# A change to a kernel

A Trainium2 kernel in Tile. Each change is traced through the code before it is run; then its result is given, and at the end why.

## The inputs

From the reference program:

~~~python
D_MODEL = 1024
BATCH = 1
SEQ = 512
DEPTH = 1
SSD_EXPAND = 2
SSD_D_INNER = SSD_EXPAND * D_MODEL
SSD_HEAD_DIM = 64
SSD_N_HEADS = SSD_D_INNER // SSD_HEAD_DIM
SSD_N_GROUPS = 4
SSD_HEADS_PER_GROUP = SSD_N_HEADS // SSD_N_GROUPS
SSD_D_STATE = 128
SSD_CONV_WIDTH = 4
SSD_CHUNK = 128
SSD_CONV_DIM = SSD_D_INNER + 2 * SSD_N_GROUPS * SSD_D_STATE
DT_MIN = 1e-3
DT_MAX = 1e-1
SC_WIDTH = D_MODEL
SC_CONV_WIDTH = 3
N_BRANCHES = 2
D_FF = 2816
FFN_CONV_WIDTH = 3
EPS = 1e-6
IN_SPLIT_SIZES = (SSD_D_INNER, SSD_CONV_DIM, SSD_N_HEADS,
                  SC_WIDTH, SC_WIDTH, SC_WIDTH, N_BRANCHES * D_MODEL)
D_IN_PROJ = sum(IN_SPLIT_SIZES)
HEAD_DIM = 64
MIX_WIDTH = D_MODEL
FOURIER_WIDTH = MIX_WIDTH // 2
ATTN_WIDTH = MIX_WIDTH - FOURIER_WIDTH
N_FOURIER_GROUPS = FOURIER_WIDTH // HEAD_DIM
N_SLOTS = ATTN_WIDTH // HEAD_DIM
DILATED_CONFIGS = ((128, 1), (512, 4), (2048, 16))
N_CFG = len(DILATED_CONFIGS)
N_ATTN_HEADS = N_SLOTS * N_CFG
NORM_EPS = 1e-6
def setup_inputs(seed=0):
    out = dict(first_inputs(seed))
    for name, value in second_inputs(seed + 1).items():
        if name != "x":
            out[name + "_2"] = value
    return out
def setup_inputs(seed=0):
    import zlib
    import numpy as np
    out = dict(_drawn_inputs(seed))
    spreads = {}
    factors = {'mix_post_g': 3.247,
     'ssd_conv_b': 8.0,
     'ssd_d': 4.335,
     'ssd_norm_g': 5.893,
     'ffn_pre_g': 2.853,
     'ffn_post_g': 3.795,
     'ffn_conv_b': 6.899,
     'norm_w_2': 6.819,
     'q_norm_w_2': 8.0,
     'k_norm_w_2': 8.0}
    for name, (base, spread) in spreads.items():
        noise = np.random.default_rng([zlib.crc32(name.encode()), seed]).standard_normal(out[name].shape)
        drawn = base * np.exp(spread * noise) if base else spread * noise
        out[name] = __import__('jax').numpy.asarray(drawn.astype(out[name].dtype))
    for name, factor in factors.items():
        out[name] = (out[name] * factor).astype(out[name].dtype)
    return out
~~~

## The kernel

This version passes the check below. Parts that the changes do not touch are left out, as marked.

~~~python
from contextlib import ExitStack
import concourse.bass as bass
import concourse.tile as tile
from concourse import mybir
from concourse._compat import with_exitstack
F32 = mybir.dt.float32
F32R = mybir.dt.float32r
I32 = mybir.dt.int32
AF = mybir.ActivationFunctionType
ALU = mybir.AluOpType
AX = mybir.AxisListType
S = 512
D = 1024
EPS = 1e-6
DI = 2048
NH = 32
DFF = 2816
KFF = DFF // 128
O_XBC = 2048
O_DT = 5120
O_SC = 5152
O_GT = 8224
@with_exitstack
def hybrid_fourier_attention_kernel(ctx: ExitStack, tc: tile.TileContext, A: dict, out: bass.AP):
# ... lines 25 to 28 left out
    cst = ctx.enter_context(tc.tile_pool(name="cst", bufs=1))
    wp = ctx.enter_context(tc.tile_pool(name="wp", bufs=2))
    hp = ctx.enter_context(tc.tile_pool(name="hp", bufs=1))
    pp = ctx.enter_context(tc.tile_pool(name="pp", bufs=2, space=bass.MemoryType.PSUM))
    sp = ctx.enter_context(tc.tile_pool(name="sp", bufs=4))
    def psum(tag):
        return pp.tile([128, 512], F32, tag=tag, bufs=4 if tag == "mm" else 2, name=tag)
    def mm(ps, l, r, start, stop):
        nc.tensor.matmul(ps, l, r, start=start, stop=stop)
    def mm3(ps, a, b, start=True, stop=True):
        mm(ps, a[0], b[0], start, False)
        mm(ps, a[0], b[1], False, False)
        mm(ps, a[1], b[0], False, stop)
    def act(o, i, f=AF.Copy, **kw):
        return nc.scalar.activation(out=o, in_=i, func=f, **kw)
    def tt(o, a, b, op):
        return nc.vector.tensor_tensor(out=o, in0=a, in1=b, op=op)
    def ts(o, a, s1, op0, s2=None, op1=None):
        if op1 is None:
            nc.vector.tensor_scalar(out=o, in0=a, scalar1=s1, scalar2=None, op0=op0)
        else:
            nc.vector.tensor_scalar(out=o, in0=a, scalar1=s1, scalar2=s2, op0=op0, op1=op1)
    def stt(o, a, s, b, op0, op1):
        nc.vector.scalar_tensor_tensor(out=o, in0=a, scalar=s, in1=b, op0=op0, op1=op1)
    MUL, ADD, SUB = ALU.mult, ALU.add, ALU.subtract
    ALL = slice(None)
    def split(src, h, l, scale=None):
        if scale is None:
            return act(h, src), tt(l, src, h.bitcast(F32), SUB)
        else:
            act(h, src, scale=scale)
            stt(l, src, scale, h.bitcast(F32), MUL, SUB)
    def cut(p, *ix):
        return tuple(t[ix] for t in p)
    def pair(pool, shape, tag, bufs=1):
        return (pool.tile(shape, F32R, tag=tag + "h", name=tag + "h", bufs=bufs),
                pool.tile(shape, F32R, tag=tag + "l", name=tag + "l", bufs=bufs))
    def rsqrt(v, w):
        t = lambda nm, dt=F32: sp.tile([128, w], dt, tag=f"rs_{nm}{w}", name=nm, bufs=4 if w == 1 else 1)
        y0 = t("y0", I32)
        ts(y0, v.bitcast(I32), -0.5, MUL, float(0x5F3759DF), ADD)
        y = y0.bitcast(F32)
        for last in (False, True):
            a, z, p = t("a"), t("z"), t("p")
            if w == 1:
                stt(z, y, v, y, MUL, MUL)
            else:
                tt(a, y, y, MUL)
                tt(z, a, v, MUL)
            yn = t("y1" if last else "ym")
            if last:
                ts(p, z, -0.5, MUL, 1.5, ADD)
                tt(yn, p, y, MUL)
            else:
                r = t("r")
                ts(p, z, 0.375, MUL, -1.25, ADD)
                tt(r, p, z, MUL)
                stt(yn, r, 1.875, y, ADD, MUL)
            y = yn
        return y
    def rrms(ss, n, w):
        v = sp.tile([128, w], F32, tag=f"rs_v{w}", name="v", bufs=4 if w == 1 else 1)
        ts(v, ss, 1.0 / n, MUL, EPS, ADD)
        return rsqrt(v, w)
    def rrms2(sa, sb):
        t = lambda nm: sp.tile([128, 1], F32, tag=f"rr_{nm}", name=nm)
        v, q, y, z, p, r = (t(n) for n in "vqyzpr")
        if sa is None:
            e = eps
        else:
            e = t("e")
            ts(e, sa, D * EPS, ADD)
        act(q, sb, AF.Sqrt, bias=e)
        tt(v, sb, e, ADD)
        nc.vector.reciprocal(out=y, in_=q)
        stt(z, y, v, y, MUL, MUL)
        ts(p, z, -0.5 * D ** 0.5, MUL, 1.5 * D ** 0.5, ADD)
        tt(r, p, y, MUL)
        return r
    def wraw(w, c0, nc_, k0, nk):
        raw = wp.tile([128, nk, nc_], F32, tag="wr", name="wr")
        nc.sync.dma_start(
            out=raw, in_=w[k0 * 128:(k0 + nk) * 128, c0:c0 + nc_].rearrange("(k p) c -> p k c", p=128))
        return raw
    def wsub(raw):
        sh = [128, raw.shape[1], raw.shape[2]]
        h = wp.tile(sh, F32R, tag="wh", name="wh", bufs=4)
        l = wp.tile(sh, F32R, tag="wl", name="wl", bufs=4)
        split(raw, h, l)
        return (h, l)
    def proj_n(ps, wc, hT, sl=ALL, k0=0):
        nk = wc[0].shape[1]
        for k in range(nk):
            mm3(ps, cut(wc, ALL, k), cut(hT, ALL, k0 + k, sl), k == 0, k == nk - 1)
    def units_n(w, c0, n, hT, fin, k0=0, nk=8, l0=0, tag="mm"):
        box = {}
        per = min(2048 // (nk * 128), n)
        def unit(i):
            if i % per == 0:
                box["raw"] = wraw(w, c0 + i * 128, min(per, n - i) * 128, k0, nk)
            o = (i % per) * 128
            wc = wsub(box["raw"][:, :, o:o + 128])
            ps = psum(tag)
            proj_n(ps, wc, hT, k0=l0)
            fin(i, ps)
        return [lambda i=i: unit(i) for i in range(n)]
    def units_s(w, c0, lhs, fin, first=None, late=None):
        box = {}
        wd = 256 if first else 512
        per = 1024 // wd
        def unit(o, st):
            if st == 0 and o == 0 and first:
                box["w"] = first
            elif st == 0:
                raws = [wraw(w, c0 + o, wd, k0, 2 * per) for k0 in range(0, 8, 2 * per)]
                with after(late):
                    box["w"] = [wsub(r[:, i:i + per]) for r in raws for i in (0, per)]
            ps = psum("mm")
            for k in range(8):
                mm3(ps[:, 0:wd], cut(lhs, ALL, k, slice(st * 128, st * 128 + 128)), cut(box["w"][k // per], ALL, k % per),
                    k == 0, k == 7)
            fin(slice(o, o + wd), st, ps[:, 0:wd])
        return [lambda o=o, st=st: unit(o, st) for o in range(0, 512, wd) for st in range(4)]
    def after(ins):
        stack = ExitStack()
        for i in ins or []:
            stack.enter_context(tc.issue_after(i))
        return stack
    def weave(main, side):
        done = 0
        for i, m in enumerate(main):
            m()
            upto = (i + 1) * len(side) // len(main)
            while done < upto:
                side[done]()
                done += 1
        for f in side[done:]:
            f()
    ident = cst.tile([128, 128], F32, name="ident")
    ones = cst.tile([128, 128], F32, name="ones")
    nc.vector.memset(ones, 1.0)
    eps = cst.tile([128, 1], F32, name="eps")
    nc.vector.memset(eps, D * EPS)
    NCA, NCB, NCC, NCD = 120, 120, 88, 88
    cols = cst.tile([128, NCA + NCB + NCC + NCD], F32, name="cols")
    def v128(ap):
        return ap.rearrange("(t p) -> t p", p=128)
    def load_cols(parts, c0, n):
        st = sp.tile([128, 128], F32, tag="colst", name="colst", bufs=2)
        r = 0
        for ap, cnt in parts:
            nc.sync.dma_start(out=st[r:r + cnt, :], in_=ap)
            r += cnt
        def put():
            ps = psum("tr")
            nc.tensor.transpose(ps[:, 0:n], st[0:n, :], ident[0:n, 0:n])
            nc.vector.tensor_copy(cols[:, c0:c0 + n], ps[:, 0:n])
        return put
    C_MG, C_AB, C_SCW, C_SG, C_QW, C_KW = 0, 8, 56, 80, 96, 108
    C_CW = NCA
    C_CB = C_CW + 96
    C_FW = NCA + NCB
    C_FW2 = NCA + NCB + NCC
    C_FB = C_FW2 + 44
    def col(i, n=1):
        return cols[:, i:i + n]
    hT = (hp.tile([128, 8, S], F32R, tag="hh", name="hh"), hp.tile([128, 8, S], F32R, tag="hl", name="hl"))
    c_col = cst.tile([128, 8], F32, name="c_col")
    sds = ExitStack()
    sd = sds.enter_context(tc.tile_pool(name="sd", bufs=1))
    start = ExitStack()
    s0 = start.enter_context(tc.tile_pool(name="s0", bufs=1))
    crow = s0.tile([8, 128], F32, name="crow")
    xt = [s0.tile([128, D], F32, tag=f"x{st}", name=f"x{st}") for st in range(4)]
    sc_segs = [O_SC + D, O_SC + 2 * D, O_SC]
    raw_a, raw_w = {}, {}
    def load_x(st):
        nc.sync.dma_start(out=xt[st], in_=x_d[st * 128:(st + 1) * 128, :])
    def load_ada(k):
        t = raw_a[k] = s0.tile([128, 8, 256], F32, tag="adar", name="adar", bufs=3)
        for i, c0 in ((0, D), (1, 0)):
            nc.sync.dma_start(
                out=t[:, :, i * 128:(i + 1) * 128],
                in_=ada_w[:, c0 + k * 128:c0 + (k + 1) * 128].rearrange("(k p) c -> p k c", p=128))
    def load_w0(k):
        t = raw_w[k] = s0.tile([128, 768], F32, tag="w0r", name="w0r", bufs=3)
        for i, c0 in enumerate(sc_segs):
            nc.sync.dma_start(out=t[:, i * 256:(i + 1) * 256], in_=w_in[k * 128:(k + 1) * 128, c0:c0 + 256])
    def norm_x(st):
        sq = s0.tile([128, D], F32, tag="sq", name="sq")
        ss = sp.tile([128, 1], F32, tag="ss", name="ss")
        act(sq, xt[st], AF.Square, accum_out=ss)
        return rrms2(None, ss)
    def ada_sum(k):
        accs = [s0.tile([128, 256], F32, tag=f"ada{i}", name=f"acc{i}", bufs=2) for i in range(2)]
        for j in range(8):
            a = accs[j % 2]
            if j < 2:
                ts(a, raw_a[k][:, j, :], c_col[:, j:j + 1], MUL)
            else:
                stt(a, raw_a[k][:, j, :], c_col[:, j:j + 1], a, MUL, ADD)
        tt(accs[0], accs[0], accs[1], ADD)
        return accs[0]
    ab1 = sp.tile([128, 8], F32, tag="ab1", name="ab1", bufs=1)
    pss = [psum("mm") for _ in range(4)] + [psum("aux") for _ in range(2)]
    mod = sp.tile([128, 16], F32, tag="mod", name="mod", bufs=1)
    w0, pts = [], {}
    def split_w0(k):
        wc = pair(s0, [128, 768], "w0", 3)
        act(wc[0], raw_w[k])
        nc.gpsimd.tensor_tensor(out=wc[1], in0=raw_w[k], in1=wc[0].bitcast(F32), op=SUB)
        w0.append(wc)
    def turn_x(k, sts=range(4)):
        if k not in pts:
            pts[k] = psum("tr")
        for st in sts:
            nc.tensor.transpose(pts[k][:, st * 128:(st + 1) * 128], xt[st][:, k * 128:(k + 1) * 128], ident)
    def mod_k(k, acc):
        ps = psum("tr")
        for i in range(2):
            mm(ps[:, i:i + 1], acc[:, i * 128:(i + 1) * 128], ones[:, 0:1], True, True)
        ts(mod[:, 2 * k:2 * k + 1], ps[:, 0:1], ab1[:, k:k + 1], ADD, col(C_MG + k), MUL)
        tt(mod[:, 2 * k + 1:2 * k + 2], ps[:, 1:2], col(C_AB + k), ADD)
    def h_k(k):
        sb = dict(scale=mod[:, 2 * k:2 * k + 1], bias=mod[:, 2 * k + 1:2 * k + 2])
        pt = pts.pop(k)
        act(hT[0][:, k, :], pt, AF.Identity, **sb)
        hf = s0.tile([128, S], F32, tag="hf", name="hf", bufs=2)
        act(hf, pt, AF.Identity, **sb)
        return lambda: tt(hT[1][:, k, :], hf, hT[0][:, k, :].bitcast(F32), SUB)
    with tc.manual_schedule(engines={mybir.EngineType.DVE, mybir.EngineType.Activation}):
        nc.sync.dma_start(out=crow, in_=A["c"].rearrange("o (t p) -> (o t) p", p=128))
        nc.sync.dma_start(out=ident, in_=A["ident"])
        for st in range(2):
            load_x(st)
        load_ada(0)
        load_x(2)
        put = load_cols(
            [(v128(A["mix_pre_g"][0]), 8), (v128(A["ada_b"][0]), 48),
             (A["sc_conv_w"][0].rearrange("k (t p) -> (k t) p", p=128), 24),
             (v128(A["ssd_norm_g"][0]), 16), (A["q_norm_w_2"].rearrange("(t h) d -> t (h d)", h=2), 12),
             (A["k_norm_w_2"].rearrange("(t h) d -> t (h d)", h=2), 12)], 0, NCA)
        load_x(3)
        load_w0(0)
        load_ada(1)
        load_w0(1)
        cps = psum("tr")
        nc.tensor.transpose(cps[:, 0:8], crow, ident[0:8, 0:8])
        act(c_col, cps[:, 0:8], AF.Silu)
        r = [norm_x(st) for st in range(2)]
        for st in range(2):
            act(xt[st], xt[st], scale=r[st])
        turn_x(0, (0, 1))
        acc = ada_sum(0)
        r = norm_x(2)
        ts(xt[2], xt[2], r, MUL)
        put()
        ts(ab1, col(C_AB + 8, 8), 1.0, ADD)
        mod_k(0, acc)
        r = norm_x(3)
        ts(xt[3][:, 0:256], xt[3][:, 0:256], r, MUL)
        turn_x(0, (2, 3))
        split_w0(0)
        low = h_k(0)
        act(xt[3][:, 256:], xt[3][:, 256:], scale=r)
        acc = ada_sum(1)
        low()
        split_w0(1)
        turn_x(1)
        mod_k(1, acc)
        h_k(1)()
    def next_k(k):
        load_ada(k)
        load_w0(k)
        split_w0(k)
        turn_x(k)
        mod_k(k, ada_sum(k))
        h_k(k)()
    def proj_k(k):
        for i, ps in enumerate(pss):
            mm3(ps, cut(w0[k], ALL, slice(i * 128, i * 128 + 128)), cut(hT, ALL, k), k == 0, k == 7)
    for k in range(8):
        if k < 6:
            next_k(k + 2)
        proj_k(k)
    start.close()
    scs = ExitStack()
    scp = scs.enter_context(tc.tile_pool(name="scp", bufs=2, side="right", reuse_waits="tile"))
    scT = pair(scp, [128, 8, S], "scT")
    load_cols([(A["ssd_conv_w"][0].rearrange("k (t p) -> (k t) p", p=128), 96), (v128(A["ssd_conv_b"][0]), 24)],
              NCA, NCB)()
    load_cols([(A["ffn_conv_w"][0, 0:2].rearrange("k (t p) -> (k t) p", p=128), 88)], NCA + NCB, NCC)()
    load_cols([(v128(A["ffn_conv_w"][0, 2]), 44), (v128(A["ffn_conv_b"][0]), 44)], NCA + NCB + NCC, NCD)()
    ymix_d = tc.dram_tile([D, S], F32, name="ymix_d")
    gate_d = tc.dram_tile([D, S], F32, name="gate_d")
    mod_d = tc.dram_tile([4, D], F32, name="mod_d")
    arow_d = tc.dram_tile([1, 128 * 128], F32, name="arow_d")
    def sc_tile(j, cs, ph, pb):
        t = scp.tile([128, S], F32, tag="sct", name="sct")
        tt(t, ph, cs, MUL)
        a = scp.tile([128, S], F32, tag="sca", name="sca")
        act(a, t, scale=col(C_SCW + 16 + j))
        stt(a[:, 1:], t[:, :S - 1], col(C_SCW + 8 + j), a[:, 1:], MUL, ADD)
        stt(a[:, 2:], t[:, :S - 2], col(C_SCW + j), a[:, 2:], MUL, ADD)
        tt(a, pb, a, MUL)
        split(a, scT[0][:, j, :], scT[1][:, j, :])
    def sc_evac(pc):
        cs = scp.tile([128, S], F32, tag="cs", name="cs", bufs=3)
        act(cs, pc)
        return cs
    for j in range(2):
        sc_tile(j, sc_evac(pss[j]), pss[2 + j], pss[4 + j])
    main = []
    box = {}
    for jp in range(1, 4):
        def fc(i, ps):
            box["c", i] = sc_evac(ps)
        def fh(i, ps):
            box["h", i] = ps
        def fb(i, ps, jp=jp):
            sc_tile(jp * 2 + i, box["c", i], box["h", i], ps)
        main += units_n(w_in, O_SC + D + jp * 256, 2, hT, fc)
        main += units_n(w_in, O_SC + 2 * D + jp * 256, 2, hT, fh)
        main += units_n(w_in, O_SC + jp * 256, 2, hT, fb)
    for jp in range(4):
        def fg(i, ps):
            t2 = scp.tile([128, S], F32, tag="cs", name="t2", bufs=3)
            act(t2, ps, AF.Tanh, scale=0.5)
            box["g", i] = t2
        def fy(i, ps, jp=jp):
            ym = scp.tile([128, S], F32, tag="sct", name="ym")
            stt(ym, box["g", i], 1.0, ps, ADD, MUL)
            r0 = (jp * 2 + i) * 128
            nc.sync.dma_start(out=ymix_d[r0:r0 + 128, :], in_=ym)
        main += units_n(w_in, O_GT + D + jp * 256, 2, hT, fg)
        main += units_n(A["w_sc_out"][0], jp * 256, 2, scT, fy)
    adas = ExitStack()
    adp = adas.enter_context(tc.tile_pool(name="adp", bufs=1, reuse_waits="tile"))
    one_r = adp.tile([128, 1], F32R, name="one_r")
    act(one_r, ones[:, 0:1])
    def ada_row(r, part, half, gain, one):
        c0 = part * D + half * 512
        sl = slice(half * 512, half * 512 + 512)
        acc = adp.tile([128, 512], F32, tag="ada", name="acc1", bufs=2)
        for k0 in (0, 4):
            raw = adp.tile([128, 4, 512], F32, tag="adr", name="adr", bufs=2)
            nc.sync.dma_start(
                out=raw, in_=ada_w[k0 * 128:(k0 + 4) * 128, c0:c0 + 512].rearrange("(k p) c -> p k c", p=128))
            for k in range(4):
                if k0 + k == 0:
                    ts(acc, raw[:, 0, :], c_col[:, 0:1], MUL)
                else:
                    stt(acc, raw[:, k, :], c_col[:, k0 + k:k0 + k + 1], acc, MUL, ADD)
        row = adp.tile([1, 2, 512], F32, tag="row", name="row")
        nc.sync.dma_start(out=row[:, 0, :], in_=A["ada_b"][:, c0:c0 + 512])
        if gain is not None:
            nc.sync.dma_start(out=row[:, 1, :], in_=gain[:, sl])
        ps = psum("aux")
        parts = pair(adp, [128, 512], "ads")
        split(acc, *parts)
        for i in range(2):
            mm(ps[0:1, :], one_r, parts[i], i == 0, i == 1)
        tt(row[:, 0, :], ps[0:1, :], row[:, 0, :], ADD)
        if gain is not None:
            stt(row[:, 0, :], row[:, 0, :], 1.0 if one else 0.0, row[:, 1, :], ADD, MUL)
        nc.sync.dma_start(out=mod_d[r:r + 1, sl], in_=row[:, 0, :])
    side = []
    for r, (part, gain, one) in enumerate(
            ((2, A["mix_post_g"], False), (3, None, False), (4, A["ffn_pre_g"], True), (5, A["ffn_post_g"], False))):
        for half in range(2):
            side.append(lambda r=r, part=part, half=half, gain=gain, one=one: ada_row(r, part, half, gain, one))
    triu = sd.tile([128, 128], F32, name="triu")
    dbc = sd.tile([128, NH], F32, name="dbc")
    N1 = lambda nm: sd.tile([128, 128], F32, name=nm)
    dt, acs, dcs, eac, cdk = (N1(n) for n in ("dt", "acs", "dcs", "eac", "cdk"))
    def dt_all(i, pdt):
        dtp = adp
        nc.sync.dma_start(out=triu, in_=A["triu"])
        nc.sync.dma_start(out=dbc, in_=A["ssd_d"].broadcast_to([128, NH]))
        dtb = dtp.tile([32, 1], F32, name="dtb")
        nc.sync.dma_start(out=dtb, in_=A["ssd_dt_bias"].rearrange("o h -> h o"))
        alog = dtp.tile([128, NH], F32, name="alog")
        nc.sync.dma_start(out=alog, in_=A["ssd_a_log"].broadcast_to([128, NH]))
        dtT = dtp.tile([32, S], F32, name="dtT")
        ts(dtT, pdt[0:32, :], dtb, ADD)
        pt = psum("tr")
        for c in range(4):
            nc.tensor.transpose(pt[:, c * 32:(c + 1) * 32], dtT[:, c * 128:(c + 1) * 128], ident[0:32, 0:32])
        ptv = pt[:, 0:128]
        N2 = lambda nm: dtp.tile([128, 128], F32, name=nm)
        rl, nx, e, den, tq, t2, pl, adt, arow, alast = (
            N2(n) for n in ("rl", "nx", "sp_e", "den", "tq", "tq2", "pl", "adt", "arow", "alast"))
        ts(rl, ptv, 0.0, ALU.max)
        ts(nx, ptv, 0.0, ALU.min)
        stt(nx, nx, 2.0, ptv, MUL, SUB)
        act(e, nx, AF.Exp)
        ts(den, e, 2.0, ADD)
        nc.vector.reciprocal(out=den, in_=den)
        tt(tq, e, den, MUL)
        tt(t2, tq, tq, MUL)
        ts(pl, t2, 1.0 / 17, MUL, 1.0 / 15, ADD)
        for n in (13, 11, 9, 7, 5, 3, 1):
            tt(pl, pl, t2, MUL)
            ts(pl, pl, 1.0 / n, ADD)
        tt(pl, pl, tq, MUL)
        stt(dt, pl, 2.0, rl, MUL, ADD)
        ea = dtp.tile([128, NH], F32, name="ea")
        act(ea, alog, AF.Exp)
        v3 = lambda t: t.rearrange("p (c h) -> p c h", c=4)
        tt(v3(adt), v3(dt), ea.unsqueeze(1).to_broadcast([128, 4, NH]), MUL)
        ts(adt, adt, -1.0, MUL)
        pa = psum("tr")
        mm(pa[:, 0:128], triu, adt, True, True)
        mm(pa[:, 128:256], ones, adt, True, True)
        mm(pa[:, 256:384], adt, triu, True, True)
        nc.vector.tensor_copy(acs, pa[:, 0:128])
        nc.vector.tensor_copy(alast, pa[:, 128:256])
        nc.vector.tensor_copy(arow, pa[:, 256:384])
        nc.sync.dma_start(out=arow_d.rearrange("o (r l) -> (o r) l", l=128), in_=arow)
        tt(dcs, alast, acs, SUB)
        act(dcs, dcs, AF.Exp)
        act(eac, acs, AF.Exp)
        act(cdk, alast, AF.Exp)
    main += units_n(w_in, O_DT, 1, hT, dt_all)
    weave(main[:6], [])
    weave(main[6:-3], side)
    for f in main[-3:]:
        f()
    scs.close()
    adas.close()
    acc_s = ExitStack()
    accp = acc_s.enter_context(tc.tile_pool(name="accp", bufs=1, side="right", reuse_waits="tile"))
    yacc = accp.tile([128, 8, S], F32, name="yacc")
    ssd = ExitStack()
    s1 = ssd.enter_context(tc.tile_pool(name="s1", bufs=1, reuse_waits="tile"))
    def hb(t, c, g):
        return t[:, c * 32 + g * 8:c * 32 + g * 8 + 8].unsqueeze(2).to_broadcast([128, 8, 64])
    def h8(t):
        return t.rearrange("p (h d) -> p h d", h=8)
    def conv_silu(ps, t, a):
        act(a, ps, AF.Identity, scale=col(C_CW + 72 + t), bias=col(C_CB + t))
        for j in (1, 2, 3):
            stt(a[:, j:], ps[:, :S - j], col(C_CW + (3 - j) * 24 + t), a[:, j:], MUL, ADD)
        act(a, a, AF.Silu)
        return a
    def transposes(src):
        ps = psum("tr")
        for c in range(4):
            nc.tensor.transpose(ps[:, c * 128:(c + 1) * 128], src[:, c * 128:(c + 1) * 128], ident)
        return ps
    G = [dict() for _ in range(4)]
    def xs_units(g):
        def fin(i, ps):
            if i == 0:
                G[g]["xs"] = s1.tile([128, 4, 512], F32, tag="xs", name="xs", bufs=2)
            a = conv_silu(ps, g * 4 + i, s1.tile([128, S], F32, tag="cv", name="cv", bufs=3))
            act(G[g]["xs"][:, :, i * 128:(i + 1) * 128], transposes(a).rearrange("p (c n) -> p c n", c=4))
        return units_n(w_in, O_XBC + g * 512, 4, hT, fin)
    def bc_units(g):
        def fb(i, ps):
            bT = conv_silu(ps, 16 + g, s1.tile([128, S], F32, tag="bT", name="bT", bufs=2))
            G[g]["B"] = bT
            G[g]["Bn"] = pair(s1, [128, S], "Bn")
            split(transposes(bT), *G[g]["Bn"])
        def fc(i, ps):
            G[g]["C"] = conv_silu(ps, 20 + g, s1.tile([128, S], F32, tag="cT", name="cT", bufs=1))
            G[g]["Cp"] = pair(s1, [128, S], "Cp")
            split(G[g]["C"], *G[g]["Cp"])
        return units_n(w_in, O_XBC + DI + g * 128, 1, hT, fb) + units_n(w_in, O_XBC + DI + 512 + g * 128, 1, hT, fc)
    def z_units(g):
        def fin(sl, st, ps):
            z = s1.tile([128, 512], F32, tag="z", name="z", bufs=5)
            act(z, ps, AF.Silu)
            G[g].setdefault("z", []).append(z)
        return units_s(w_in, g * 512, hT, fin)
    def ssd_steps(g):
        q = G[g]
        st_ = {}
        def scores():
            ps = psum("aux")
            for c in range(4):
                sl = slice(c * 128, (c + 1) * 128)
                mm(ps[:, sl], q["B"][:, sl], q["C"][:, sl], True, True)
            q["scm"] = s1.tile([128, 4, 128], F32, tag="scm", name="scm")
            tt(q["scm"], ps.rearrange("p (c l) -> p c l", c=4), triu.unsqueeze(1).to_broadcast([128, 4, 128]), MUL)
            q["ss"] = sp.tile([128, 4], F32, tag="ss4", name="ss4", bufs=2)
        def prep(c):
            m = s1.tile([128, 8, 128], F32, tag="m", name="m", bufs=2)
            r0 = (c * 32 + g * 8) * 128
            nc.sync.dma_start(out=m.rearrange("p h l -> p (h l)"), in_=arow_d[:, r0:r0 + 1024].broadcast_to([128, 1024]))
            for h in range(8):
                ci = c * 32 + g * 8 + h
                ts(m[:, h, :], m[:, h, :], acs[:, ci:ci + 1], SUB, 0.0, ALU.min)
            act(m, m, AF.Exp)
            tt(m, m, q["scm"][:, c, :].unsqueeze(1).to_broadcast([128, 8, 128]), MUL)
            xd = s1.tile([128, 512], F32, tag="xd", name="xd", bufs=2)
            tt(h8(xd), h8(q["xs"][:, c, :]), hb(dt, c, g), MUL)
            st_[c] = m, xd
        def states(c):
            xdd = s1.tile([128, 512], F32, tag="xdd", name="xdd")
# ... lines 529 to 533 left out
            new = s1.tile([128, 512], F32, tag="state", name="state", bufs=2)
# ... lines 535 to 542 left out
        def out_y(c):
# ... lines 544 to 548 left out
            y = s1.tile([128, 512], F32, tag="y", name="y", bufs=2)
            tt(h8(y), h8(q["xs"][:, c, :]), dbc[:, g * 8:g * 8 + 8].unsqueeze(2).to_broadcast([128, 8, 64]), MUL)
            tt(y, yd, y, ADD)
            if c:
                yo = psum("aux")
                mm3(yo, cut(q["Cp"], ALL, slice(c * 128, (c + 1) * 128)), st_["sp"])
                yt = s1.tile([128, 512], F32, tag="yt", name="yt")
# ... lines 556 to 561 left out
        def norm():
            r = rrms(q["ss"], 512, 4)
            for c in range(4):
                ts(q["z"][c], q["z"][c], r[:, c:c + 1], MUL)
            q["yT"] = pair(accp, [128, 4, S], "yT")
        def out_t(i):
            pt = psum("tr")
            for c in range(4):
                nc.tensor.transpose(pt[:, c * 128:(c + 1) * 128], q["z"][c][:, i * 128:(i + 1) * 128], ident)
            split(pt, q["yT"][0][:, i, :], q["yT"][1][:, i, :], col(C_SG + g * 4 + i))
# ... lines 572 to 580 left out
        def fin(n, ps):
            if g == 0:
                act(yacc[:, n, :], ps)
            else:
                tt(yacc[:, n, :], ps, yacc[:, n, :], ADD)
        box = {}
        def unit(n):
            if n % 4 == 0:
                box["raw"] = wraw(A["w_ssd_out"][0], n * 128, 512, g * 4, 4)
            if n % 2 == 0:
                o = (n % 4) * 128
                box["w"] = wsub(box["raw"][:, :, o:o + 256])
            ps = psum("mm")
            for k in range(4):
                mm3(ps, cut(box["w"], ALL, k, slice((n % 2) * 128, (n % 2) * 128 + 128)), cut(G[g]["yT"], ALL, k),
                    k == 0, k == 3)
            fin(n, ps)
        return [lambda n=n: unit(n) for n in range(8)]
    def gate_units(n0, nn):
        def fin(n, ps):
            t1 = s1.tile([128, S], F32, tag="cv", name="t1g", bufs=3)
            act(t1, ps, AF.Tanh, scale=0.5)
            nc.sync.dma_start(out=gate_d[(n0 + n) * 128:(n0 + n + 1) * 128, :], in_=t1)
        return units_n(w_in, O_GT + n0 * 128, nn, hT, fin)
# ... lines 605 to 616 left out
    gr = grs.enter_context(tc.tile_pool(name="gr", bufs=1, reuse_waits="tile"))
    def row_tile(pool, ap, nm):
        t = pool.tile([128, D], F32, tag=nm, name=nm, bufs=1)
        nc.sync.dma_start(out=t, in_=ap.broadcast_to([128, D]))
        return t
    mixs = ExitStack()
    mp = mixs.enter_context(tc.tile_pool(name="mp", bufs=2, reuse_waits="tile"))
# ... lines 624 to 626 left out
    f1 = [mp.tile([128, 512], F32, tag=f"f{st}", name=f"f{st}", bufs=1) for st in range(4)]
    po = [psum("mm") for _ in range(4)]
    box = {}
    for n in range(8):
# ... lines 631 to 637 left out
        t1 = mp.tile([128, S], F32, tag="t1", name="t1r")
        nc.sync.dma_start(out=t1, in_=gate_d[n * 128:(n + 1) * 128, :])
        ym = mp.tile([128, S], F32, tag="ym", name="ymr")
        nc.sync.dma_start(out=ym, in_=ymix_d[n * 128:(n + 1) * 128, :])
        py = psum("aux")
# ... lines 643 to 649 left out
        for st in range(4):
            mm3(po[st], cut(mixT, ALL, n, slice(st * 128, st * 128 + 128)), cut(box["v"], ALL, n % 2), n == 0, n == 7)
    for st in range(4):
# ... lines 653 to 656 left out
    def new_hT(nm):
        return (hp.tile([128, 8, S], F32R, tag="hh", name=nm + "h"), hp.tile([128, 8, S], F32R, tag="hl", name=nm + "l"))
    def second_half(op, W, k0, lhs, f, part, load, gg, store, a, b, dst, ahead, scratch):
# ... lines 660 to 662 left out
        for st in range(4):
            xr = op.tile([128, D], F32, tag="xr", name="xr", bufs=3)
            load(xr, st)
            xrs.append(xr)
            ss = op.tile([128, 2], F32, tag=f"ss{st}", name=f"ss{st}")
# ... lines 668 to 671 left out
        def go(w, st, k):
            mm3(pss[st], cut(lhs[k], ALL, slice(st * 128, st * 128 + 128)), w, k == 0, k == nk - 1)
# ... lines 674 to 684 left out
        def head(st):
# ... lines 686 to 696 left out
            s3 = sp.tile([128, 2], F32, tag="s3", name="s3")
            xa = op.tile([128, D], F32, tag="xa", name="xa", bufs=2)
# ... lines 699 to 705 left out
        def tail(st, xa, s3):
            r = rrms2(s3[:, 0:1], s3[:, 1:2])
            sc = slice(st * 128, (st + 1) * 128)
            for h in range(2):
                sl = slice(h * 512, h * 512 + 512)
                if b is None:
                    ts(xa[:, sl], xa[:, sl], r, MUL)
                else:
                    stt(xa[:, sl], xa[:, sl], r, b[:, sl], MUL, ADD)
# ... lines 715 to 721 left out
        for st in range(4):
# ... lines 723 to 727 left out
    fw = fws.enter_context(tc.tile_pool(name="fw", bufs=1, side="right", reuse_waits="tile"))
    wcs0 = {}
    w_up, w_down = A["w_up"][0], A["w_down"][0]
    def ffn_ahead():
        for i, c0 in enumerate((0, DFF)):
            raw = wraw(w_up, c0, 256, 0, 8)
            for j in range(2):
                wcs0[i, j] = pair(fw, [128, 8, 128], f"w{i}{j}")
                split(raw[:, :, j * 128:(j + 1) * 128], *wcs0[i, j])
    with tc.tile_pool(name="op1", bufs=1, side="right", reuse_waits="tile") as op:
        ends = second_half(op, A["w_o"][0], 0, [cut(mixT, ALL, k) for k in range(8)], f1, None,
                    lambda t, st: nc.sync.dma_start(out=t, in_=x_d[st * 128:(st + 1) * 128, :]), gg1,
                    lambda t, st: nc.sync.dma_start(out=x1_d[st * 128:(st + 1) * 128, :], in_=t), a2, sh2, h2T, ffn_ahead,
                    lambda i: mp.tile([128, S], F32, tag=("t1", "ym")[i], name="sc"))
    mixs.close()
    ff = ExitStack()
    fp = ff.enter_context(tc.tile_pool(name="fp", bufs=2, reuse_waits="tile"))
    part = [[fp.tile([128, 512], F32, tag=f"pt{st}{h}", name=f"pt{st}{h}", bufs=1) for st in range(4)] for h in range(2)]
    def conv3(ps, t, nm):
        a = fp.tile([128, S], F32, tag=nm, name=nm)
        act(a, ps, AF.Identity, scale=col(C_FW2 + t), bias=col(C_FB + t))
        stt(a[:, 1:], ps[:, :S - 1], col(C_FW + 44 + t), a[:, 1:], MUL, ADD)
        stt(a[:, 2:], ps[:, :S - 2], col(C_FW + t), a[:, 2:], MUL, ADD)
        return a
    def perm(t):
        return t.rearrange("p (i a b) -> p b a i", a=4, b=4)
    def bai(t):
        return t.rearrange("p (b a i) -> p b a i", a=4, b=4)
# ... lines 756 to 758 left out
    KA = 12
    def ffn_pair(n, pg, pv):
        ga = conv3(pg, n, "ga")
        act(ga, ga, AF.Silu)
        va = conv3(pv, KFF + n, "va")
        tt(ga, ga, va, MUL)
        f = pair(fp, [128, S], "fT", KA)
        act(bai(f[0]), perm(ga))
        tt(bai(f[1]), perm(ga), bai(f[0].bitcast(F32)), SUB)
        fT.append(f)
    for jp in range(KFF // 2):
        order = ((0, 0), (0, 1), (1, 0), (1, 1))
        ps = {}
# ... lines 772 to 813 left out
        for st in range(4):
# ... lines 815 to 817 left out
    for st in range(4):
        tt(part[0][st], pss[st], part[0][st], ADD)
    hnT = new_hT("hn")
    def load_x1(t, b):
        v = x1_d.rearrange("(i a b) d -> b a i d", a=4, b=4)
        nc.sync.dma_start(out=t, in_=v[b])
    qws = ExitStack()
    qw = qws.enter_context(tc.tile_pool(name="qw", bufs=1, side="right", reuse_waits="tile"))
    wq0 = []
    def q_ahead():
        raw = wraw(A["w_in_2"], 1024, 256, 0, 8)
        for j in range(2):
            wq0.append(pair(qw, [128, 4, 256], f"wq{j}"))
            split(raw[:, j * 4:j * 4 + 4], *wq0[j])
    with tc.tile_pool(name="op2", bufs=1, side="right", reuse_waits="tile") as op:
        ends = second_half(op, w_down, KA, fT[KA:], part[0], part[1], load_x1, gg2,
                    lambda t, st: nc.sync.dma_start(out=x2_d[st * 128:(st + 1) * 128, :], in_=t), nw, None, hnT, q_ahead,
                    lambda i: fp.tile([128, S], F32, tag=("ga", "va")[i], name="sc"))
# ... lines 836 to 838 left out
    a0 = ctx.enter_context(tc.tile_pool(name="a0", bufs=1, reuse_waits="tile"))
    wqk = a0.tile([128, 24], F32, name="wqk")
    act(wqk[:, 0:12], col(C_QW, 12), scale=0.125)
    nc.vector.tensor_copy(wqk[:, 12:24], col(C_KW, 12))
    aqs = ExitStack()
    aq = aqs.enter_context(tc.tile_pool(name="aq", bufs=1, reuse_waits="tile"))
    ff32 = a0.tile([128, 4, S], F32, name="ff32")
    stat = [a0.tile([128, 4, 2, 4, 2], F32, name=f"st{c}") for c in range(3)]
    st0 = a0.tile([128, 4, 4, 4], F32, name="st0p")
# ... lines 848 to 851 left out
    def qk_units(c, n, cell):
        nm = "qk"[n]
        def fin(sl, st, ps):
            h0, nh = sl.start // 64, (sl.stop - sl.start) // 64
            if h0 == 0:
                if st == 0:
                    cell["n" + nm] = []
                    cell["s" + nm] = a0.tile([128, 32], F32, tag="ssq", name="ssq", bufs=2)
                cell["n" + nm].append(aq.tile([128, 512], F32, tag="qn", name="qn" + nm, bufs=8))
            act(cell["n" + nm][st][:, sl], ps)
            sq = aq.tile([128, 512], F32, tag="sq", name="sq", bufs=2)
            act(sq[:, sl], ps, AF.Square)
            o = st * 8 + h0
            nc.vector.tensor_reduce(out=cell["s" + nm][:, o:o + nh], in_=sq[:, sl].rearrange("p (h d) -> p h d", h=nh), axis=AX.X, op=ADD)
        kw = dict(first=wq0, late=ends[3]) if c == n == 0 else {}
        return units_s(w2, 1024 + n * 1536 + c * 512, hnT, fin, **kw)
    def qk_steps(c, n, cell):
        nm = "qk"[n]
        def norm():
            r = rrms(cell["s" + nm], 64, 32)
            for st in range(4):
                t = cell["n" + nm][st]
                tt(h8(t), h8(t), r[:, st * 8:st * 8 + 8].unsqueeze(2).to_broadcast([128, 8, 64]), MUL)
            cell[nm] = []
        def tr(p):
            pt = psum("tr")
            for st in range(4):
                nc.tensor.transpose(pt[:, st * 128:(st + 1) * 128], cell["n" + nm][st][:, p * 128:(p + 1) * 128], ident)
            d = aq.tile([128, S], F32, tag=f"{nm}T", name=f"{nm}T", bufs=6)
            w = wqk[:, n * 12 + c * 4 + p:n * 12 + c * 4 + p + 1]
            if c == 0:
                act(perm(d), bai(pt), scale=w)
            else:
                act(d, pt, scale=w)
            cell[nm].append(d)
        return [norm] + [lambda p=p: tr(p) for p in range(4)]
    def v_units(c, cell):
        def fin(sl, st, ps):
            if st == 0:
                if c == 0:
                    cell["vt"] = [aq.tile([128, 512], F32, tag="qn", name="vt", bufs=8) for _ in range(4)]
                else:
                    cell["v"] = av.tile([128, 5, 512], F32, tag="v", name="v", bufs=2)
            act(cell["vt"][st] if c == 0 else cell["v"][:, st, :], ps)
            if c == 0:
                dv = v_d.rearrange("(i a b) n -> b a i n", a=4, b=4)
                nc.sync.dma_start(out=dv[st], in_=cell["vt"][st])
                if st == 3:
                    v = cell["v"] = av.tile([128, 5, 512], F32, tag="v", name="v", bufs=2)
# ... lines 901 to 906 left out
    def attn_steps(c, cell):
        W = 256 if c == 0 else 128
        nb = 512 // W
        box = {}
        def span(b):
            return 64 if c == 0 and b == 0 else 0, 192 if c == 0 and b == 3 else W
        def scores(p, b0):
            if b0 == 0:
                box["bias", p] = av.tile([128, 2 * W], F32, tag="bias", name="bias", bufs=2)
# ... lines 916 to 927 left out
        def bank(p, e, b0):
# ... lines 929 to 931 left out
            P_ = av.tile([128, 512], F32, tag="P", name="P", bufs=4)
            for j in range(nb):
# ... lines 934 to 940 left out
                nc.vector.tensor_tensor_reduce(
                    out=P_[:, sl], in0=ps[:, sl], in1=bias[:, e * W + lo:e * W + hi],
                    scale=-1.0, scalar=3.0e38, op0=ADD, op1=ALU.min, accum_out=nm)
                act(P_[:, sl], P_[:, sl], AF.Exp, scale=-1.0, bias=nm, accum_out=stat[c][:, p, 1, b0 + j, e:e + 1])
            box[p, e, b0] = P_
        def turn(p, e, b0):
            P_ = box.pop((p, e, b0))
            PT = av.tile([128, 512], F32, tag="PT", name="PT", bufs=2)
# ... lines 949 to 959 left out
        def pv(p, b0):
            v, po = cell["v"], box["po", p]
            PT = [turn(p, e, b0) for e in range(2)]
            n = W // 128
            for j in range(nb):
                b = b0 + j
                for i in range(n):
                    pc = (j * n + i) * 128
                    for e in range(2):
                        h = 2 * p + e
                        mm(po[e * 64:e * 64 + 64, b * 128:b * 128 + 128], v[:, b + i, h * 64:h * 64 + 64],
                           PT[e][:, pc:pc + 128], i == 0, i == n - 1)
        def fin(p):
            o = av.tile([128, 512], F32, tag="o", name="o", bufs=2)
            if c == 0:
                act(bai(o), perm(box["po", p]))
            else:
                act(o, box["po", p])
            if c < 2:
                nc.sync.dma_start(out=o_d[c, p], in_=o)
            else:
                cell["o", p] = o
        def stats(p):
            nc.sync.dma_start(out=s0_d[p].rearrange("(b q) (s e) -> q s b e", b=4, s=2), in_=stat[0][:, p])
            nc.sync.dma_start(out=st0[:, p], in_=s0_d[p].rearrange("(i a b) j -> a i b j", a=4, b=4))
        at = [(p, b0) for p in range(4) for b0 in range(0, 4, nb)]
# ... lines 986 to 1004 left out
    def weights(p):
        f3 = lambda nm: a0.tile([128, 4, 2], F32, tag=nm, name=nm, bufs=2)
# ... lines 1007 to 1010 left out
        ws = a0.tile([128, 3, 4, 2], F32, tag="wc", name="wc", bufs=2)
# ... lines 1012 to 1019 left out
        wn = a0.tile([128, 2, 3, 4], F32, tag="wn", name="wn", bufs=2)
# ... lines 1021 to 1024 left out
        wr = a0.tile([24, 128], F32, tag="wrow", name="wrow", bufs=2)
        nc.vector.tensor_copy(wr, pt[0:24, 0:128])
        nc.sync.dma_start(out=w_d[p], in_=wr)
        t = wb[p] = av.tile([128, 3, 512], F32, tag="wb", name="wb")
# ... lines 1029 to 1031 left out
    def combine(p):
        os_ = []
        for c in range(2):
            o = av.tile([128, 512], F32, tag=f"ol{c}", name=f"ol{c}")
# ... lines 1036 to 1044 left out
        yT2[4 + p] = tuple(aq.tile([128, S], F32R, tag=nm + "T", name="ya" + nm, bufs=6) for nm in "qk")
# ... lines 1046 to 1048 left out
    fo = fos.enter_context(tc.tile_pool(name="fo", bufs=1, reuse_waits="tile"))
    H = 258
    fbox = {}
    def fourier_tables():
        dft = fo.tile([64, 128], F32, name="dft")
        nc.sync.dma_start(out=dft, in_=A["dft_c"])
        wfo = fo.tile([64, 8, 64], F32, name="wfo")
        nc.sync.dma_start(out=wfo, in_=A["w_fourier_2"].rearrange("g c d -> c g d"))
        tb = fo.tile([128, 2, 2, H], F32, name="tb")
        nc.sync.dma_start(out=tb, in_=A["dft_s"].rearrange("(k p) t h -> p t k h", p=128))
        alt = fo.tile([1, H], F32, name="alt")
        nc.sync.dma_start(out=alt, in_=A["dft_alt"])
        mf = fo.tile([128, 4, 2, 128], F32, name="mf")
        nc.gpsimd.memset(mf, 0.0)
        for t in range(2):
# ... lines 1064 to 1067 left out
            od = fo.tile([64, 4, 64], F32, tag="od", name="od", bufs=2)
# ... lines 1069 to 1071 left out
    def fourier_fold(i, ps):
        un = fo.tile([128, S], F32, tag="un", name="un", bufs=2)
        act(perm(un), bai(ps))
        ue = fo.tile([128, 384], F32, tag="ue", name="ue", bufs=2)
        uo = fo.tile([128, 256], F32, tag="uo", name="uo", bufs=2)
        rev = un[:, 511:256:-1]
        tt(ue[:, 1:256], un[:, 1:256], rev, ADD)
        tt(uo[:, 1:256], un[:, 1:256], rev, SUB)
        nc.gpsimd.memset(uo[:, 0:1], 0.0)
        nc.vector.tensor_copy(ue[:, 0:1], un[:, 0:1])
        nc.vector.tensor_copy(ue[:, 256:384], un[:, 256:384])
        fbox[i] = (ue, uo)
    def fourier_steps(i):
        def ch():
# ... lines 1086 to 1092 left out
            ve = fo.tile([128, 384], F32, tag="ve", name="ve", bufs=1)
            vo = fo.tile([128, 256], F32, tag="vo", name="vo", bufs=1)
# ... lines 1095 to 1097 left out
        def sq():
# ... lines 1099 to 1106 left out
            o = fo.tile([128, H], F32, tag="fo_o", name="fo_o", bufs=1)
# ... lines 1108 to 1122 left out
    av = aqs.enter_context(tc.tile_pool(name="av", bufs=1, reuse_waits="tile"))
    yp = ctx.enter_context(tc.tile_pool(name="yp", bufs=1, side="right", reuse_waits="tile"))
# ... lines 1125 to 1133 left out
    def silu2(o, ps):
        act(o, ps, AF.Tanh, scale=0.5)
        stt(o, o, 1.0, ps, ADD, MUL)
    def fg(i, ps):
        g = yp.tile([128, S], F32, tag="gs", name="gs", bufs=4)
        silu2(g, ps)
        yT2["g", i] = g
    def ff_(i, ps):
        g = yp.tile([128, S], F32, tag="gf", name="gf", bufs=1)
        silu2(g, ps)
        tt(bai(g), bai(g), perm(ff32[:, i, :]), MUL)
        yT2[i] = tuple(aq.tile([128, S], F32R, tag="qn", name="yf", bufs=8) for _ in range(2))
        split(g, *yT2[i], 0.5)
    weave(units_n(w2, 5632, 4, hnT, fg) + units_n(w2, 512, 4, hnT, ff_), attn_steps(2, cells[2]))
    op = ctx.enter_context(tc.tile_pool(name="op3", bufs=1, side="right", reuse_waits="tile"))
    ov = out.rearrange("o (i a b) d -> b a (o i) d", a=4, b=4)
    for half in range(2):
        raws = [wraw(A["w_out_2"], half * 512, 512, k0, 4) for k0 in (0, 4)]
        wcs = [wsub(raws[k // 2][:, (k % 2) * 2:(k % 2) * 2 + 2]) for k in range(4)]
        for st in range(4):
# ... lines 1154 to 1156 left out
            xr = op.tile([128, 512], F32, tag="xo", name="xo", bufs=3)
# ... lines 1158 to 1167 left out
    time = (16 * i + 4 * a + b).reshape(-1)
# ... lines 1169 to 1181 left out
    same = (tp[None, :] % 16) == (tp[:, None] % 16)
# ... lines 1183 to 1187 left out
_INS = ["x", "c", "ada_w", "ada_b", "mix_pre_g", "mix_post_g", "w_in", "ssd_conv_w", "ssd_conv_b",
# ... lines 1189 to 1191 left out
def kernel(**inputs):
# ... lines 1193 to 1199 left out
    for name, a in given.items():
        arrays[f"in_{name}_dram"] = a
        args[name] = nc.dram_tensor(f"in_{name}_dram", a.shape, mybir.dt.from_np(a.dtype), kind="ExternalInput").ap()
    o = nc.dram_tensor("out_0_dram", (1, S, D), F32, kind="ExternalOutput").ap()
# ... lines 1204 to 1208 left out
~~~

## The check

Each version is built for the chip and then run in the instruction-level simulator with its race detector on. The run must end, and the outputs must be finite and agree with the reference within bounds. A version can fail by a data race, a semaphore race, a deadlock, NaN or inf, wrong values, a read of memory that it has not written, or a refusal by the build. The simulator fills memory that was never written with NaN and refuses most reads of bytes that still belong to an earlier tile. Tile gives a tile its slot at its first write; tiles of one tag take their slots in the order in which the code first writes them, while other ready work may be reordered; a deadlock over slots is found when the kernel is built.

## Change 1, to the kernel above

~~~diff
--- before.py
+++ after.py
@@ -243,10 +243,12 @@
             pts[k] = psum("tr")
         for st in sts:
             nc.tensor.transpose(pts[k][:, st * 128:(st + 1) * 128], xt[st][:, k * 128:(k + 1) * 128], ident)
-    def mod_k(k, acc):
+    def lanes(acc):
         ps = psum("tr")
         for i in range(2):
             mm(ps[:, i:i + 1], acc[:, i * 128:(i + 1) * 128], ones[:, 0:1], True, True)
+        return ps
+    def mod_k(k, ps):
         ts(mod[:, 2 * k:2 * k + 1], ps[:, 0:1], ab1[:, k:k + 1], ADD, col(C_MG + k), MUL)
         tt(mod[:, 2 * k + 1:2 * k + 2], ps[:, 1:2], col(C_AB + k), ADD)
     def h_k(k):
@@ -279,30 +281,30 @@
         for st in range(2):
             act(xt[st], xt[st], scale=r[st])
         turn_x(0, (0, 1))
-        acc = ada_sum(0)
-        r = norm_x(2)
-        ts(xt[2], xt[2], r, MUL)
+        ps = lanes(ada_sum(0))
         put()
+        r = [norm_x(st) for st in (2, 3)]
         ts(ab1, col(C_AB + 8, 8), 1.0, ADD)
-        mod_k(0, acc)
-        r = norm_x(3)
-        ts(xt[3][:, 0:256], xt[3][:, 0:256], r, MUL)
+        mod_k(0, ps)
+        for st in (2, 3):
+            ts(xt[st][:, 0:256], xt[st][:, 0:256], r[st - 2], MUL)
         turn_x(0, (2, 3))
         split_w0(0)
         low = h_k(0)
-        act(xt[3][:, 256:], xt[3][:, 256:], scale=r)
+        for st in (2, 3):
+            act(xt[st][:, 256:], xt[st][:, 256:], scale=r[st - 2])
         acc = ada_sum(1)
         low()
         split_w0(1)
         turn_x(1)
-        mod_k(1, acc)
+        mod_k(1, lanes(acc))
         h_k(1)()
     def next_k(k):
         load_ada(k)
         load_w0(k)
         split_w0(k)
         turn_x(k)
-        mod_k(k, ada_sum(k))
+        mod_k(k, lanes(ada_sum(k)))
         h_k(k)()
     def proj_k(k):
         for i, ps in enumerate(pss):
~~~

### Trace

1. The diff, hunk by hunk.
 - Hunk 1 splits the old `mod_k(k, acc)`. `lanes(acc)` takes `psum("tr")` and issues two matmuls into columns 0 and 1. `mod_k(k, ps)` keeps the two VectorE lines that read that tile with `ab1` and `cols`.
 - Hunk 2a: `ps = lanes(ada_sum(0))` now stands before `put()`. `norm_x(2)` and `norm_x(3)` both follow `put()`. Tags touched are PSUM `tr`, `sq`, `ss` and `rr_*`.
 - Hunk 2b: `mod_k(0, ps)` precedes the scaling of `xt[2]` and `xt[3]`, with columns 0:256 on VectorE and columns 256: on ScalarE.
 - Hunk 2c: `mod_k(1, lanes(acc))`, and in `next_k` `mod_k(k, lanes(ada_sum(k)))`.

2. Operands of hunk 1. The matmuls are the old ones: `acc[:, i * 128:(i + 1) * 128]` against `ones[:, 0:1]`, each with start and stop true, 128 partitions by 1 column. The second start clears the written-bits of the bank but not the data, as the Trainium skill's PSUM page states, and nothing accumulates afterwards, so column 0 keeps its value. `ones` is written by its memset long before, and `acc` by `ada_sum`. The operands are legal.

3. Scaling of `xt[2]` and `xt[3]`. Is each element scaled exactly once, and only after its norm is taken? `norm_x(st)` reads the whole of `xt[st]` in `act(sq, xt[st], AF.Square, accum_out=ss)`, and the scaling in place comes after it. VectorE covers 0:256 and ScalarE 256:1024, which are disjoint and complete. `turn_x(0, (2, 3))` reads columns 0:128, inside the VectorE part, after the `ts` lines. `turn_x(1)` reads 128:256, also in that part. `turn_x(2)` reads 256:384, written by the `act` lines traced before it. The index `r[st - 2]` gives r[0] and r[1]. This closes.

4. Small tiles. `r = [norm_x(st) for st in (2, 3)]` keeps two results alive. `rr_r` comes from `sp` with bufs=4. The four calls of `norm_x` produce four `rr_r` tiles, and the first pair is last read by the scaling of `xt[0]` and `xt[1]`. `ss` has 4 buffers as well. `sq` has one, but it is written and released within each `act`. No slot is short here.

5. PSUM tag `tr`. In `psum`, `bufs=4 if tag == "mm" else 2`, so `tr` has two slots, call them A and B. First writes in the order of the code, for the version before:
 - `cps` in A, released after `act(c_col, cps[:, 0:8], AF.Silu)`.
 - `pts[0]` in B from `turn_x(0, (0, 1))`, released only after the two `act` reads of `pt` in `h_k(0)`.
 - the tile of `put()` in A, released after its `tensor_copy` into `cols`.
 - the `ps` of `mod_k(0)` in A, released after the `ts` and `tt` that read it.
 - `pts[1]` and then the `ps` of `mod_k(1)`.
 At most two were live at any point.

6. The same walk for the version after.
 - `cps` takes A and is released after the Silu, on which `ada_sum(0)` depends through `c_col`.
 - `turn_x(0, (0, 1))` first writes `pts[0]`, which takes B. It still has half its columns to receive, from `turn_x(0, (2, 3))`, and its readers are in `h_k(0)`.
 - `ps = lanes(ada_sum(0))` first writes the next `tr` tile, which takes A. Its readers are the two lines of `mod_k(0, ps)`.
 - `put()` runs `ps = psum("tr")` and `nc.tensor.transpose(ps[:, 0:n], st[0:n, :], ident[0:n, 0:n])`. This is a third `tr` tile, while A and B are both held.

7. Can either slot come free before the transpose of `put()`? Slot A is released after `ts(mod[:, 2 * k:2 * k + 1], ps[:, 0:1], ab1[:, k:k + 1], ADD, col(C_MG + k), MUL)` and the `tt` with `col(C_AB + k)`. Both read `cols[:, 0:NCA]`. The only writer of those columns is `nc.vector.tensor_copy(cols[:, c0:c0 + n], ps[:, 0:n])` in `put()`, and `ab1` too is made from `col(C_AB + 8, 8)`. So freeing A needs the copy of `put()`, the copy needs its transpose, and the transpose needs a slot.

8. Slot B. `h_k(0)` reads `pts[0]` with `scale=mod[:, 0:1]` and `bias=mod[:, 1:2]`, which `mod_k(0, ps)` writes. That again needs `cols`, hence `put()`. B therefore waits on the same transpose.

9. Might the scheduler escape by giving `put()` its slot before `lanes`? Tiles of one tag get their slots at first write in the order in which the code writes them, and the code writes the `lanes` tile first. DVE and Activation are moreover under `tc.manual_schedule`, so `tensor_copy` stands ahead of `mod_k(0)` on VectorE. Even the other order of release is impossible, because the dependence through `cols` is one of data. Nor does the local name `ps` matter: `put` has its own.

10. Could `put()` draw on a different tag or pool? `pss` holds the four `mm` and two `aux` tiles, which are separate tags, and `put()` names `"tr"` outright. Those separate tags offer it nothing.

11. Remaining places. In `mod_k(1, lanes(acc))` and in `next_k`, `turn_x(k)` then `lanes` then `mod_k` give the same order of `tr` writes as before, two live at a time, with `cols` already filled. Those places hold.

12. Weighing. The scaling split, the small tiles and the later `mod_k` calls close. The start-up order needs three live `tr` tiles, `pts[0]`, the `lanes` tile and the `put()` tile, from two slots, and both holders are freed only through data that `put()` produces. The cycle does not depend on timing, so every schedule meets it. The forecast is a deadlock over slots, found when the kernel is built.

Verdict before the run: it deadlocks (chance of passing: 3 in 100).

### Result

The version deadlocked.

~~~text
DeadlockException: Deadlock detected!
Tile tr_179 (needed by I-180, InstMatmult from kernel.py::184) is waiting for a slot of tag 'tr' (without tag= or offset=, a tile's tag is its name) of pool 'pp' (bufs=2); all of that tag's slots are held by tr_162, tr_176.
Tile adar_367 (needed by I-368, InstDMACopy from kernel.py::210) is waiting for a slot of tag 'adar' (without tag= or offset=, a tile's tag is its name) of pool 's0' (bufs=3); all of that tag's slots are held by adar_120, adar_259, adar_313.
Tile w0r_370 (needed by I-371, InstDMACopy from kernel.py::216) is waiting for a slot of tag 'w0r' (without tag= or offset=, a tile's tag is its name) of pool 's0' (bufs=3); all of that tag's slots are held by w0r_123, w0r_262, w0r_316.
Tile colst_631 (needed by I-632, InstDMACopy from kernel.py::180) is waiting for a slot of tag 'colst' (without tag= or offset=, a tile's tag is its name) of pool 'sp' (bufs=2); all of that tag's slots are held by colst_108, colst_625.
Tile wh_808 (needed by I-810, InstActivation from kernel.py::43) is waiting for a slot of tag 'wh' (without tag= or offset=, a tile's tag is its name) of pool 'wp' (bufs=4); all of that tag's slots are held by wh_684, wh_715, wh_748, wh_777.
Tile wr_948 (needed by I-949, InstDMACopy from kernel.py::110) is waiting for a slot of tag 'wr' (without tag= or offset=, a tile's tag is its name) of pool 'wp' (bufs=2); all of that tag's slots are held by wr_806, wr_884.
If the tiles on a line above must be live at the same time, raise bufs= for their tag or give some of them another tag.
  line 1206, in kernel: with tile.TileContext(nc) as tc:
~~~

## Trying a fix

Steps 6 to 8 found this fault: tr_179, wanted by the InstMatmult at line 184, is the tile of put(); tr_162 and tr_176 are pts[0] and the lanes tile. The other lines only queue behind it. The repair must let put() finish before lanes takes a slot.

~~~diff
--- before.py
+++ after.py
@@ -282,6 +282,7 @@
             act(xt[st], xt[st], scale=r[st])
         turn_x(0, (0, 1))
-        ps = lanes(ada_sum(0))
+        acc = ada_sum(0)
         put()
+        ps = lanes(acc)
         r = [norm_x(st) for st in (2, 3)]
         ts(ab1, col(C_AB + 8, 8), 1.0, ADD)
~~~

The tile of put() now takes the slot that cps leaves and frees it after the copy into cols, which needs neither pts[0] nor mod. The lanes tile follows there, so at most two tr tiles are live. The sums of ada_sum(0) still precede the copy on VectorE, both norms still follow put(), and lanes stays apart from mod_k. No tile or byte is added; the remaining risk is a second fault in the reordered start that the deadlock hid. Chance of passing: 95 in 100.

The patched version passed the check.

The run confirms that with `put()` between `ada_sum(0)` and `lanes(acc)` the version builds and passes; the patched version was not run on a chip. The patch cures the fault but gives up the early lane matmuls of the first step, which now wait for the copy. "The repair must let put() finish before lanes takes a slot" is too strict: tracing `turn_x(0, (0, 1))` after `put()` would also leave two live, untested.

## Why change 1 failed

The deciding rule comes from the check's description: tiles of one tag get their slots at first write, in the order in which the code writes them. Before the change, `put()` stood ahead of `mod_k(0, acc)`, which then held both the lane matmuls and their readers. So the copy into `cols` freed a `tr` slot before the lane tile asked for one, and `pts[0]` alone was held across `put()`.

On a chip. The build stops while the instructions are being ordered, so no program exists and nothing reaches a chip.

The trace in hindsight. The forecast was right. Step 6 decided it by counting three live `tr` tiles against two slots, and steps 7 and 8 by showing that the release of both holders depends on `put()`. The message agrees with step 9, since `put()` got no slot ahead of `lanes`, and with step 10, since it names tag `tr` of pool `pp` with bufs=2. The pass of the patched version bears out steps 3, 4 and 11 for the rest of the change. No deciding step rested on left-out lines.

To carry over. When a change moves the first write of a tile ahead of that of another tile of the same tag, count the live tiles of that tag at that point, and check whether the last readers of the holders need data that the waiting tile must produce, or stand behind its instructions in an engine's fixed order.
